# A change to a kernel

A Trainium2 kernel in raw Bass. Each change is traced through the code before it is run; then its result is given, and at the end why.

## The inputs

From the reference program:

~~~python
D_MODEL = 1024
BATCH = 1
SEQ = 256
DEPTH = 2
N_MEM = 256
N_MIXERS = 2
D_MIX = D_MODEL
XA_HEADS = 4
XA_HEAD_DIM = D_MODEL // 16
D_XA = XA_HEADS * XA_HEAD_DIM
D_TOK = D_MIX - D_XA
CONV_WIDTH = 3
ML_HEADS = 4
ML_HEAD_DIM = D_TOK // ML_HEADS
ML_CHUNK = 64
QK_CONV_WIDTH = 4
D_FF = 256 * int(math.ceil(8 * D_MODEL / 3 / 256))
LN_EPS = 1e-5
DEEPNORM_ALPHA = (2.0 * DEPTH) ** 0.25
DEEPNORM_BETA = (8.0 * DEPTH) ** -0.25
N_CONV_LAYERS = (DEPTH + 1) // 2
N_MLSTM_LAYERS = DEPTH // 2
D_IN_CONV = 3 * D_TOK + D_XA
D_IN_MLSTM = 4 * D_TOK + 2 * ML_HEADS + D_XA
DEPTH_2 = 1
CHUNK = 64
MAX_STREAM_CHUNKS = 64
POOL_WINDOWS = (2, 4, 8, 16)
POOL_GROUPS = len(POOL_WINDOWS)
D_POOL = D_MODEL // 2
POOL_GW = D_POOL // POOL_GROUPS
D_CONV = D_MODEL // 2
CONV_WIDTH_2 = 31
N_HEADS = 8
QK_NOPE = 64
QK_ROPE = 32
V_HEAD = 64
Q_LORA = 384
KV_LORA = 256
ROPE_THETA = 10000.0
Q_BLOCK = 128
N_BRANCH = 3
OFF_CONV = D_POOL
OFF_Q = OFF_CONV + 2 * D_CONV
N_EXPERTS = 16
def setup_inputs(seed=0):
    out = dict(first_inputs(seed))
    for name, value in second_inputs(seed + 1).items():
        if name != "x":
            out[name + "_2"] = value
    return out
def setup_inputs(seed=0):
    import zlib
    import numpy as np
    out = dict(_drawn_inputs(seed))
    spreads = {}
    factors = {'head_norm_g': 4.162,
     'b_gate_2': 2.727,
     'conv_b_2': 3.393,
     'conv_ln_g_2': 3.398,
     'conv_ln_b_2': 8.0,
     'q_norm_g_2': 8.0,
     'kv_norm_g_2': 4.369,
     'ln2_b_2': 2.796,
     'pool_scale_2': 5.841}
    for name, (base, spread) in spreads.items():
        noise = np.random.default_rng([zlib.crc32(name.encode()), seed]).standard_normal(out[name].shape)
        drawn = base * np.exp(spread * noise) if base else spread * noise
        out[name] = jnp.asarray(drawn.astype(out[name].dtype))
    for name, factor in factors.items():
        out[name] = (out[name] * factor).astype(out[name].dtype)
    return out
~~~

## The kernel

This version passes the check below. Parts that the changes do not touch are left out, as marked.

~~~python
import collections
import math
from contextlib import ExitStack
import numpy as np
import concourse.bass as bass
from concourse import mybir
from concourse.alu_op_type import AluOpType as ALU
D = 1024
T = 256
FF = 2816
NEXP = 16
NG = 4
# ... lines 13 to 48 left out
            tiles.append(("w_in_conv", (0,), 0, 8, n, n + 256))
    mixed(0)
    first_ffn(0, 1)
    memory(1, 0)
    first_ffn(1, 0)
    memory(1, 1)
    tiles.append(("w_gates", (), 0, 8, 0, 36))
    tiles.append(("w_in_mlstm", (0,), 0, 8, 3080, 3336))
    rows("w_in_mlstm", (0,), 8, 1536, 2304)
    for j in range(3):
        for part in range(2):
            n = 768 * part + 256 * j
            tiles.append(("w_in_mlstm", (0,), 0, 8, n, n + 256))
    rows("w_in_mlstm", (0,), 8, 2304, 3072)
    mixed(1)
    first_ffn(1, 1)
    rows("w_in_2", (0,), 8, 1536, 2208)
    for j in range(2):
        for part in range(2):
            n = 512 + 512 * part + 256 * j
            tiles.append(("w_in_2", (0,), 0, 8, n, n + 256))
    rows("w_in_2", (0,), 8, 0, 512, 4)
    tiles.append(("w_uq_2", (0,), 0, 3, 0, 512))
    tiles.append(("w_uq_2", (0,), 0, 3, 512, 768))
    tiles.append(("w_ukv_2", (0,), 0, 2, 0, D))
    def gates(b):
        for j in range(4):
            n = 2208 + 1024 * b + 256 * j
            tiles.append(("w_in_2", (0,), 0, 8, n, n + 256))
    def proj(name):
        for j in range(2):
            tiles.append((name, (0,), 0, 4, 512 * j, 512 * j + 512))
    gates(0)
    proj("pool_proj_2")
    gates(1)
    gates(2)
    proj("mla_proj_2")
    proj("conv_proj_2")
    rows("w_out_2", (0,), 8, 0, D)
    tiles.append(("ple_proj_2", (0,), 0, 2, 0, D))
    return tiles
def tile_width(t):
    return (t[3] - t[2]) * (t[5] - t[4])
PARAMS = [("conv_w", 18), ("qkconv", 48), ("conv_dw", 124), ("conv_b", 4), ("conv_g", 4), ("conv_lb", 4),
          ("b_gate", 24), ("pool_scale", 4), ("q_g", 3), ("kv_g", 2), ("pool_w", 512),
          ("ident", 128), ("mask", 384), ("invf", 16), ("b_gates", 1)]
POFF = {}
_o = 0
for _n, _w in PARAMS:
    POFF[_n] = (_o, _o + _w)
    _o += _w
NPAR = _o
ROWS = 8 + 16 + 768
NR, NS, LOOK, OPEN = 4, 4, 2, 0
CHUNKS = FF // 256
AR = 10500
FIXED = 4
RANKED = NEXP - FIXED
HALVES = [[(0, 64, q), (64, 128, q + 1)] for q in (0, 2, 5, 7, 9)]
PIECES = HALVES + [[(32 * i, 32 * i + 32, 4) for i in range(3)] + [(96, 128, 11)], [(32 * i, 32 * i + 32, 12 + i) for i in range(4)]]
ROOM = 4 * [64] + [96] + 6 * [64] + 5 * [32]
JOBS, PASSES = len(PIECES), 4
WSLOTS = 15
LATE = (2 * 512, 3 * 512, 4 * 512)
ONCE = (0, 8, 12, 17)
EROWS = 768
def halved(v, n, j):
    return (v, n, j) == (0, JOBS - 1, 5)
def job_columns(n):
    return sorted({q for _, _, q in PIECES[n]})
def group_jobs(G):
    return range(2 * G - 1, 2 * G + 1) if G else range(1)
def group_of(n):
    return (n + 1) // 2
def group_at(n):
    return 128 * ((n - 1) % 2) if n else 0
GROUPS = JOBS // 2 + 1
def spans(n):
    out = {}
    for p0, p1, q in PIECES[n]:
# ... lines 129 to 135 stand in the diff
        if n < JOBS:
            order.extend((n, q, j) for j in js for q in job_columns(n))
    def gate(*cs):
        order.extend(("gate", 0, c) for c in cs if gated)
    gate(0)
    parts(0, 0, 1, 2, 3, 4, 5)
    parts(1, 0, 1, 2, 3)
    for n in range(2, JOBS + 1):
        parts(n, 0, 1)
        parts(n - 1, 4, 5)
        if n in GATE_AT:
            gate(GATE_AT[n])
        parts(n, 2, 3)
    return order
class Signal:
    def __init__(self, sem, step=1):
        self.sem, self.step, self.value, self.after, self.dry = sem, step, 0, {}, True
    def up(self, *events):
        self.value += self.step
        for event in events:
            self.after[event] = self.value
        return self.sem, self.step
    def at(self, *event):
        return self.sem, self.after.get(event, self.step) if self.dry else self.after[event]
    def now(self):
        return self.sem, max(self.value, self.step)
    def mark(self, *event):
        self.after[event] = self.value
    def knows(self, *event):
        return event in self.after
Pass = collections.namedtuple("Pass", "pe act dve whi_made wlo_made")
class Need:
    def __init__(self, e):
        self.e, self.met = e, {}
    def wait_ge(self, sem, value):
        if self.met.get(id(sem), 0) < value:
            self.e.wait_ge(sem, value)
            self.met[id(sem)] = value
class Counting:
    def __getattr__(self, name):
        return lambda *a, **k: self
    def __enter__(self):
        return self
    def __exit__(self, *a):
        return False
class Stream:
    def __init__(self, prepare, end):
        self.prepare, self.taken, self.made, self.end = prepare, 0, 0, end
    def upto(self, i):
        while self.made <= min(i, self.end - 1):
            self.prepare(self.made)
            self.made += 1
    def tile(self, look=LOOK):
        self.upto(self.taken + look)
        self.taken += 1
    def ahead(self, look=LOOK):
        self.upto(self.taken + look - 1)
    def rows(self, ntile, hook={}, tail=False, opened=False):
        for group in row_groups(ntile, tail, opened):
            if not (opened and group[0] == 0):
                for i in range(len(group)):
                    self.tile(LOOK + len(group) - 1 - i)
            for j in group:
                if j in hook:
                    hook[j]()
def row_groups(ntile, tail, opened):
    groups = [[j] for j in range(ntile)]
    if opened:
        groups = [[0, 1]] + groups[2:]
    if tail:
        groups = groups[:-2] + [[ntile - 2, ntile - 1]]
    return groups
def blocks(ap, n):
    return ap.rearrange("p (b n) -> p b n", n=n)
def flat3(z):
    return z.rearrange("p b n -> p (b n)")
EARLY = (("ffn_w_gate", (0, 0), 0, 8, 0, 256), ("ffn_w_up", (0, 0), 0, 8, 0, 256))
def part_cuts(t):
    kb = t[3] - t[2]
    if t in EARLY:
# ... lines 216 to 224 left out
def program(nc, A, out):
# ... lines 226 to 229 left out
    with ctx:
# ... lines 231 to 460 left out
        def tensor(e):
# ... lines 462 to 480 left out
            def claim(b, *key):
                if b in holder:
                    need.wait_ge(*emptied(holder[b]))
                holder[b] = key
                place[key] = bank_t[b]
                return bank_t[b]
            def bank(*key):
                st["bank"] += 1
                return claim((st["bank"] - 1) % 4, *key)
# ... lines 490 to 557 left out
            def big_rows(tag, name, ntile, hi, lo, wait, splits=((0, 512), (512, 1024)), n0=None, hook={}, tail=False, amid=(), first_amid=(),
                         opened=None, turns={}):
                y = opened["y"] if opened else [claim(4 + j, "y", tag, j) for j in range(2)]
                outs = [[(y[i][:, 0:c1 - c0], c0, c1) for i, (c0, c1) in enumerate(splits)], None]
                for group in row_groups(ntile, tail, opened):
                    begun = opened and group[0] == 0
                    ws = opened["w"] if begun else [Tile(name, n0) for _ in group]
                    for t in range(1 if begun else 0, 2):
                        if (group[0], t) in turns:
                            turns[group[0], t]()
                        if outs[t] is None:
                            y = [claim(6 + j, "y", tag, 2 + j) for j in range(2)]
# ... lines 570 to 595 left out
            def ffn(f, n, opened=None):
# ... lines 597 to 604 left out
                for c in range(CHUNKS):
# ... lines 606 to 614 left out
                    if 0 < c < CHUNKS - 1:
                        w, d = Tile("ffn_w_down"), pend.pop(0)
                        y = y or [claim(4 + j, "y", ("ffn", f), j) for j in range(4)]
# ... lines 618 to 661 left out
            def values(l, pair):
                b = claim(4, "mixedT", l) if pair == 0 else place["mixedT", l]
# ... lines 664 to 681 left out
            def mlstm_mixer():
# ... lines 683 to 694 left out
                def weights(i):
                    b = claim(5 + i, "decay", i)
# ... lines 697 to 768 left out
            latents = {"w": [Tile("w_in_2"), Tile("w_in_2")], "y": [claim(4 + j, "y", "latent", j) for j in range(2)]}
# ... lines 770 to 778 left out
            def latents_turned():
                for n, blks in enumerate(LATENT_BANKS):
                    b = claim((4, 6, 5)[n], "latentT", n)
# ... lines 782 to 813 left out
            y = [claim(4 + j, "y", "uq", j) for j in range(4)]
# ... lines 815 to 845 left out
                    pool_groups()
            project("pool_proj_2", mhi[:, 0:4, :], mlo[:, 0:4, :], lambda k: need.wait_ge(*dve.at("poolT", 3)),
                    [claim(4 + j, "y", "pool", j) for j in range(4)])
            def turn_qk(h):
                b = bank("qkT", h)
                need.wait_ge(*dve.at("rope"))
                need.wait_ge(*act.at("kf", 1))
                for n, src in enumerate((qf, kf)):
                    for t in range(2):
                        ins = tr(b[0:96, 256 * n + 128 * t:256 * n + 128 * t + 128], src[:, t, h, :], 128)
                ins.then_inc(*pe.up(("bank", ("qkT", h))))
            def scores(h):
                i = h % 2
                b = claim(6 + i, "scores", h)
                need.wait_ge(*act.at("qkT", h))
                mm(b[:, 0:128], qkT[i][:, 0, 0:128], qkT[i][:, 1, 0:128], True, True)
                ins = mm(b[:, 128:384], qkT[i][:, 0, 128:256], qkT[i][:, 1, :], True, True)
                ins.then_inc(*pe.up(("bank", ("scores", h))))
            def turn_p(h):
                b = bank("pT", h)
                need.wait_ge(*act.at("S", h))
                for n in range(3):
                    ins = tr(b[:, 128 * n:128 * n + 128], S[h % 3][:, 128 * n:128 * n + 128], 128)
                ins.then_inc(*pe.up(("bank", ("pT", h))))
            def values(h):
                p = pTb[h % 2]
                if h == 0:
                    for t in range(2):
                        claim(4 + t, "heads", t)
                o = [place["heads", t] for t in range(2)]
                need.wait_ge(*act.at("pT", h))
                mm(o[0][:, 64 * h:64 * h + 64], p[:, 0:128], va_s[:, 0, h, :], True, True)
                mm(o[1][:, 64 * h:64 * h + 64], p[:, 128:256], va_s[:, 0, h, :], True, False)
                mm(o[1][:, 64 * h:64 * h + 64], p[:, 256:384], va_s[:, 1, h, :], False, True).then_inc(*pe.up(("values", h)))
            for step in range(12):
                for back, stage in ((4, values), (3, turn_p), (1, scores), (0, turn_qk)):
                    if 0 <= step - back < 8:
                        stage(step - back)
                gate_half()
            gate_half()
            b = bank("mean")
            need.wait_ge(*pool.at("ones"))
            for k in range(4):
                need.wait_ge(*dve.at("tap", k, 30))
                ins = mm(b[:, 0:256], ones, ca[:, k, :], k == 0, k == 3)
            ins.then_inc(*pe.up(("bank", ("mean",))))
            gate_half()
            gate_half()
            for q in range(2):
                b = bank("headsT", q)
                need.wait_ge(*dve.at("empty", ("heads", 1)))
                for k in range(2):
                    for t in range(2):
                        ins = tr(b[:, 256 * k + 128 * t:256 * k + 128 * t + 128], ob_s[:, t, 128 * (2 * q + k):128 * (2 * q + k) + 128], 128)
                ins.then_inc(*pe.up(("bank", ("headsT", q))))
            b = bank("var")
            need.wait_ge(*act.at("sq"))
            for t in range(2):
                for k in range(4):
                    ins = mm(b[:, t:t + 1], sq[:, k, 128 * t:128 * t + 128], ones[:, 0:1], k == 0, k == 3)
            ins.then_inc(*pe.up(("bank", ("var",))))
            gate_half()
            b = bank("rstd")
            need.wait_ge(*dve.at("dg"))
            mm(b[:, 0:256], ones, dg, True, True).then_inc(*pe.up(("bank", ("rstd",))))
            assert gate["n"] == 24
            project("mla_proj_2", mhi[:, 0:4, :], mlo[:, 0:4, :], lambda k: need.wait_ge(*dve.at("headsT", 1)),
                    [claim(4 + j, "y", "mla", j) for j in range(4)])
            project("conv_proj_2", mhi[:, 4:8, :], mlo[:, 4:8, :], lambda k: need.wait_ge(*dve.at("convT")),
                    [bank("convp", j) for j in range(4)])
            big_rows("out2", "w_out_2", 4, mhi, mlo, lambda j, k: need.wait_ge(*dve.at("merged", j)), tail=True)
            def affinities(t):
                if t == 0:
                    claim(4, "router")
                b = place["router",]
                need.wait_ge(*router_in.at("router"))
                for k in range(8):
                    need.wait_ge(*act.at("xT7", t, k // 4))
                    ins = mm(b[:, 16 * t:16 * t + 16], xT7[:, k, 128 * t:128 * t + 128], wr[:, k, :], k == 0, k == 7)
                if t:
# ... lines 926 to 932 stand in the diff
                w = blocks(wslots[i_slot(0, i)], T)
                for k in range(8):
                    if k == at:
                        step()
                    ins = mm(b[:, 256 * t:256 * t + 256], xT7[:, k, 128 * t:128 * t + 128], w[:, k, :], k == 0, k == 7)
                if t:
                    ins.then_inc(*pe.up(("bank", ("pleg", c)), ("used", 0, "gate", c)))
            turned(7, 0)
            w = Tile("ple_proj_2")
            def embedded(t, n):
                b = bank("ple", t, n)
                rows_of(w, t, hhi[:, 0, :, :], hlo[:, 0, :, :], 0, [(b[:, :], 512 * n, 512 * n + 512)], True, True,
                        lambda k: need.wait_ge(*dve.at("pT")), [[("bank", ("ple", t, n))] + ([w.used()] if t and n else [])])
            embedded(0, 0)
            embedded(0, 1)
            affinities(0)
            turned(7, 1)
            embedded(1, 0)
            affinities(1)
            embedded(1, 1)
            def placing():
                b = bank("places")
                need.wait_ge(*dve.at("chosen"))
                need.wait_ge(*pool.at("earlier"))
                mm(b[:, 0:16], earlier, oh1[:, 0, :], True, True)
                mm(b[:, 16:32], earlier, oh1[:, 1, :], True, False)
                mm(b[:, 16:32], allone, oh1[:, 0, :], False, True)
                mm(b[:, 32:48], allone, oh1[:, 0, :], True, False)
                mm(b[:, 32:48], allone, oh1[:, 1, :], False, True).then_inc(*pe.up(("bank", ("places",))))
            def spread():
                b = bank("placesT")
                need.wait_ge(*dve.at("columns"))
                for t in range(2):
                    ins = tr(b[0:16, 128 * t:128 * t + 128], posq[:, t, :], 128)
                ins.then_inc(*pe.up(("bank", ("placesT",))))
            gate_part(0, 0)
            gate_part(0, 1, 2, placing)
            def experts(v, s):
                def job(n):
                    return JOBS * v + n
                def weights_in(n, q, j, width=D):
                    i = enumber[v][n, q, j]
                    need.wait_ge(*slot_in[i_slot(v, i)].at("we", v, i))
                    return blocks(wslots[i_slot(v, i)], width)
                def gather(G):
                    need.wait_ge(*s.dve.at("pick", v, G))
                    for t in range(2):
                        need.wait_ge(*dve.at("token", t))
                    w_ = 128 * len(group_jobs(G))
                    for q in range(4):
                        b = bank("gather", v, G, q)
                        for k in range(2):
                            c = 128 * (2 * q + k)
                            for z, src in enumerate((tok_hi, tok_lo)):
                                for t in range(2):
                                    ins = mm(b[:, 256 * k:256 * k + w_], src[:, t, c:c + 128], gsel[:, t, 0:w_], z == 0 and t == 0,
                                             z == 1 and t == 1)
                        ins.then_inc(*s.pe.up(("bank", ("gather", v, G, q))))
                def weighted(G):
                    b = bank("weights", v, G)
                    need.wait_ge(*dve.at("columns"))
                    for i, n in enumerate(group_jobs(G)):
                        c = group_at(n)
                        for p0, p1, q in PIECES[n]:
                            for t in range(2):
                                ins = mm(b[p0:p1, i:i + 1], gsel[:, t, c + p0:c + p1].bitcast(f32), wgtq[:, t, q:q + 1], t == 0, t == 1)
                    ins.then_inc(*s.pe.up(("bank", ("weights", v, G)), ("picked", v, G)))
                def up(n, j):
                    if j == 0:
                        claim(4 + 2 * (n % 2), "egate", v, n)
                        claim(5 + 2 * (n % 2), "eup", v, n)
                    out = [place["egate", v, n], place["eup", v, n]]
                    c0 = group_at(n)
                    ws = [(p0, p1, weights_in(n, q, j)) for p0, p1, q in PIECES[n]]
                    need.wait_ge(*s.act.at("gx", v, group_of(n), j))
                    for k in (2 * j, 2 * j + 1):
                        for z in range(2):
                            for p0, p1, w in ws:
                                ins = mm(out[z][p0:p1, :], xes[group_of(n) % 2][:, k, c0 + p0:c0 + p1], w[:, k % 2, 512 * z:512 * z + 512], k == 0, k == 7)
                    ins.then_inc(*s.pe.up(("used", v, n, j), *([("up", v, n)] if j == 3 else [])))
# ... lines 1013 to 1044 left out
                def scatter_last(n, i):
                    for t in range(2):
                        claim(4 + 2 * t + i, "back", v, n, i, t)
# ... lines 1048 to 1078 left out
                for n in range(2, JOBS + 1):
# ... lines 1080 to 1094 left out
                    if n in GATE_AT:
                        gate(GATE_AT[n])
# ... lines 1097 to 1113 left out
        def scalar(e):
# ... lines 1115 to 1502 left out
            def gate_part(c):
                need.wait_ge(*pe.at("bank", ("pleg", c)))
                if c:
                    need.wait_ge(*dve.at("opened", c - 1))
                e.activation(pg, blocks(place["pleg", c][:, :], T), ACT.Sigmoid).then_inc(*act.up(took(("pleg", c)), ("pg", c)))
# ... lines 1508 to 1518 left out
            def experts(v, s):
# ... lines 1520 to 1554 left out
                for n in range(2, JOBS + 1):
# ... lines 1556 to 1562 left out
                    if n in GATE_AT:
                        gate(GATE_AT[n])
# ... lines 1565 to 1588 left out
        def vector(e):
# ... lines 1590 to 2140 left out
            def experts(v, s, part=range(JOBS + 1), amid=None):
# ... lines 2142 to 2181 left out
                def add(n, i):
                    if n == JOBS - 1 and v in (0, PASSES - 1):
                        return
                    for t in range(2):
# ... lines 2186 to 2194 left out
                        if v == 0 and n == max(GATE_AT):
# ... lines 2196 to 2211 left out
                def enriched():
                    for t in range(2 if v == 0 else 0):
                        for c in range(GATES):
                            need.wait_ge(*dve.at("opened", c))
                        for i in range(2):
                            need.wait_ge(*dve.at("added", t, 0, max(GATE_AT) - 1, i))
# ... lines 2218 to 2244 left out
                for n in part:
# ... lines 2246 to 2258 left out
                    if n in GATE_AT:
                        gate(GATE_AT[n])
# ... lines 2261 to 2264 left out
                    if n == max(GATE_AT):
# ... lines 2266 to 2623 left out
~~~

## The check

Each version is built for the chip and then run in the instruction-level simulator with its race detector on. The run must end, and the outputs must be finite and agree with the reference within bounds. A version can fail by a data race, a semaphore race, a deadlock, NaN or inf, wrong values, a read of memory that it has not written, or a refusal by the build. The simulator fills memory that was never written with NaN and refuses most reads of bytes that still belong to an earlier tile. The race detector takes semaphore waits and drains, with what follows from them, as order. Queue order serves between TensorE's matmuls and transposes, except in the row-tile case below; on another engine it does not order a compute instruction's write after an earlier compute instruction's read, whatever the distance. It also counts as data races, when nothing orders them, two engines on one PSUM bank and 32-partition quadrant, reads included; two matmuls from different row tiles of one tiling mode into one bank and quadrant; and two Pool instructions in which different Q7 cores both read or both write the same 16 partitions, the cores being counted from each operand's start partition. A wait on an engine's compute instruction covers its earlier compute instructions. Most reads of SBUF or PSUM bytes last written under another tensor's name are refused, padding included.

## Change 1, to the kernel above

~~~diff
--- before.py
+++ after.py
@@ -129,7 +129,7 @@
         out[q] = (min(p0, out.get(q, (p0, p1))[0]), p1)
     return [(p0, p1, q) for q, (p0, p1) in sorted(out.items())]
 GATES = 4
-GATE_AT = {3: 1, 4: 2, 5: 3}
+GATE_AT = {4: 1, 5: 2, 6: 3}
 def expert_tiles(gated):
     order = []
     def parts(n, *js):
@@ -926,7 +926,7 @@
                     ins.then_inc(*pe.up(("bank", ("router",))))
             def gate_part(c, t, at=None, step=None):
                 if t == 0:
-                    claim((7, 4, 6, 4)[c], "pleg", c)
+                    claim((7, 6, 4, 6)[c], "pleg", c)
                 b = place["pleg", c]
                 i = enumber[0]["gate", 0, c]
                 need.wait_ge(*slot_in[i_slot(0, i)].at("we", 0, i))
~~~

### Trace

1. The diff, hunk by hunk.
 - `GATE_AT = {4: 1, 5: 2, 6: 3}`: gates 1, 2 and 3 run one job later. It touches the tile order in `expert_tiles`, the loops on tensor, scalar and vector, and `max(GATE_AT)`, which goes from 5 to 6.
 - `claim((7, 6, 4, 6)[c], "pleg", c)`: the PSUM bank of gate 1 goes 4→6, gate 2 6→4, gate 3 4→6.

2. Loop range. `PIECES` has 5 + 1 + 1 = 7 entries, so `JOBS` is 7 and `range(2, JOBS + 1)` is 2..7. Keys 4, 5 and 6 are all reached, so each gate runs once, and `assert gate["n"] == 24` belongs to an earlier phase.

3. Weight order. Does the stream still match its consumer? `expert_tiles` places each of gates 1, 2 and 3 after `parts(n - 1, 4, 5)` and before `parts(n, 2, 3)`, under the same dictionary that the engine loops test. `gate_part` finds its tile by `enumber[0]["gate", 0, c]`, not by a constant, and waits `slot_in[...].at("we", 0, i)`. The total count is unchanged. The halved tile (0, 6, 5) comes in `parts(6, 4, 5)` at n = 7, still behind every gate, so its index is unchanged. The slot code that refills is left out, but indices come from the order.

4. Banks by hand. `up(n, 0)` claims 4 + 2*(n % 2) and 5 + 2*(n % 2).
 - n = 4: `up(4)` has 4 and 5; gate 1 takes 6, last held by `egate` of job 3.
 - n = 5: `up(5)` has 6 and 7; gate 2 takes 4, held by `egate` of job 4.
 - n = 6: `up(6)` has 4 and 5; gate 3 takes 6, held by `egate` of job 5.

 The old table had the same parity relation (n = 3 with 4, n = 4 with 6, n = 5 with 4). Had the bank tuple stayed, gate 1 at n = 4 would have claimed the bank of the open `egate` 4. The new tuple avoids that.

5. Is reuse ordered against the readers? `claim` executes `need.wait_ge(*emptied(holder[b]))` before it hands over a bank. ScalarE's `gate_part` posts `took(("pleg", c))` on the sigmoid that reads the bank. `up(5, 0)` waits on pleg 1 in 6, `up(6, 0)` on pleg 2 in 4, and `scatter_last`, with t = 1, i = 0, claims 4 + 2 = 6 behind pleg 3. The Trainium skill's PSUM page makes bank × quadrant sharing by two engines an error, and these waits keep them apart.

6. Could the later gate make a cycle? ScalarE waits pe's ("bank", ("pleg", c)) and `dve.at("opened", c - 1)`. Gate c - 1 is one iteration earlier in every engine's loop, so `pg` is released before the next sigmoid needs it. TensorE's claim at n = 6 needs job 5's egate emptied, whose matmuls ended in iteration 5. No wait points forward in the printed lines.

7. `max(GATE_AT)` on VectorE. `enriched()` waits `added` for job max - 1: formerly 4 at n = 5, now 5 at n = 6. `add(5, i)` does not meet the early return, since `n == JOBS - 1` means 6. So the event exists, one iteration later, like the caller at `if n == max(GATE_AT):`. All four `opened` events precede it as well, gate 3 being printed earlier in the same iteration.

8. The special branch in `add`, `if v == 0 and n == max(GATE_AT):`. Formerly it ran for job 5. Now it would be job 6, and for v = 0 `add` has already returned. Is an order between `enriched` and the next accumulation lost? The VectorE page says the DRAIN after each op does not make a same-engine read after write safe, and the race detector wants a wait or an explicit drain, so this matters. The branch body and the final accumulation that replaces `add(6)` are left out. Likely, by the tile order in `expert_tiles`: `scatter_last` for job 6 follows job 6's activations, whose `up(6)` parts 2 and 3 come after gate 3 on TensorE. If VectorE produces job 6's product after `enriched`, the TensorE wait on it covers `enriched`, and the final VectorE read behind `scatter_last` inherits that order. The hidden lines could contradict this; no printed line shows an unordered access.

9. Values. The gates use `xT7`, their own weights and `pg`; nothing in the sums depends on the job number. Enrichment joins the running sum after job 5 rather than job 4, and only rounding order changes.

10. Weighing. The bank rotation and the stream shift agree. The riskiest access is gate 3's write to bank 6, closed by `need.wait_ge(*emptied(holder[b]))`. The remaining doubt is the skipped branch in `add`, where a lost wait would be a data race. The forecast is a pass.

Verdict before the run: it passes the check (chance of passing: 66 in 100).

### Result

The version passed the check. It also gave the right result on a Trainium2 chip.

## Why change 1 passed

A near version deadlocked:

~~~text
DeadlockException: Deadlock detected!
simulate(): machine quiescent with 8 timeline(s) still parked — deadlock:
  Core 0: ACT waits for PE, PE waits for ACT.
  The program has branches, so an instruction said to be still to come may never run.
  Core 0: ACT is stuck at I-5092 (EventSemaphore, just before kernel.py:1507): s_pe (Sem100) is 519 and must be >= 520. PE I-17773 (Matmult, kernel.py:466) would add 1, but comes 16 instructions after I-17757, where PE is stuck; 40 more instructions would add to it.
[cut]
~~~

From that version to this one:

~~~diff
--- before.py
+++ after.py
@@ -927,5 +927,5 @@
             def gate_part(c, t, at=None, step=None):
                 if t == 0:
-                    claim((7, 4, 6, 4)[c], "pleg", c)
+                    claim((7, 6, 4, 6)[c], "pleg", c)
                 b = place["pleg", c]
                 i = enumber[0]["gate", 0, c]
~~~

The easiest place to break is the bank that a gate takes while a job is half done. `expert_tiles` puts the gate between `parts(n, 0, 1)` and `parts(n, 2, 3)`, and `up` claims banks 4 + 2*(n % 2) and 5 + 2*(n % 2) at j == 0, so job n's sums are open when `gate_part` claims. With `GATE_AT = {4: 1, 5: 2, 6: 3}` those are banks 4/5, 6/7 and 4/5. `claim((7, 6, 4, 6)[c], "pleg", c)` takes 6, 4 and 6, always the other pair, whose `egate` belongs to job n - 1.

The near version keeps `(7, 4, 6, 4)`. Gate 1 at n = 4 then claims bank 4, held by `egate` of job 4. `need.wait_ge(*emptied(holder[b]))` waits for the release of a bank whose last matmuls, j == 3, come later on TensorE.

The message agrees: ACT is parked just before `gate_part`'s sigmoid, waiting for s_pe >= 520. The increment at I-17773 comes 16 instructions after I-17757, where PE is stuck, matching the gate's 2 × 8 matmuls. That this is gate 1 is likely; the message does not name it. The deciding rule is the code's own claim order.

The trace in hindsight. The forecast was right. Step 4 decided it: it recounted the banks and saw that the old tuple would claim the bank of "the open `egate` 4", though it did not call that a deadlock; the near version's run does. Step 10 named the wait in `claim` as the closing line; that wait orders the reuse, while the tuple keeps it from waiting on the gate's own job. One detail of step 6 is false: gate c - 1 is not always one iteration earlier, since gate 0 runs before the loop while gate 1 runs at n = 4; it is still earlier, so the step's conclusion stands. Steps 3, 7 and 8 rested partly on left-out lines: the slot refill, the caller of `enriched`, and the body under `n == max(GATE_AT)` that job 6 never reaches because `add` returns. The simulator pass settles that no race or wrong value showed there; the chip run gave the right result.

To carry over. When work that claims a PSUM bank moves to another loop trip, recount which banks the half-finished accumulation of that trip holds: a claim that waits for such a bank to be emptied, ahead of the matmuls that finish it on the same queue, deadlocks.
